# A change to a kernel

A Trainium2 kernel in raw Bass. Each change is traced through the code before it is run; then its result is given, and at the end why.

## The inputs

From the reference program:

~~~python
D_MODEL = 1024
BATCH = 1
SEQ = 256
DEPTH = 2
CONV_DIM = 512
CONV_WIDTH = 3
RET_HEADS = 4
RET_HEAD_DIM = 128
RET_DIM = RET_HEADS * RET_HEAD_DIM
GLA_HEADS = 4
GLA_KEY_HEAD_DIM = 64
GLA_VAL_HEAD_DIM = 128
GLA_KEY_DIM = GLA_HEADS * GLA_KEY_HEAD_DIM
GLA_VAL_DIM = GLA_HEADS * GLA_VAL_HEAD_DIM
GLA_GATE_RANK = 16
GLA_GATE_TAU = 16.0
N_BRANCHES = 3
CHUNK = 64
D_FF = (((8 * D_MODEL + 2) // 3 + 255) // 256) * 256
ROPE_BASE = 10000.0
EPS = 1e-6
IN_COLS = 3 * CONV_DIM + 4 * RET_DIM + 2 * GLA_KEY_DIM + 2 * GLA_VAL_DIM + GLA_GATE_RANK + N_BRANCHES * D_MODEL
GRID_W = 64
CTX_LEN = 256
CONV_K = 31
MLSTM_HEADS = 4
MLSTM_DIM = 1024
MLSTM_HEAD_DIM = MLSTM_DIM // MLSTM_HEADS
MLSTM_CHUNK = 64
M_INIT = -1e30
ATTN_HEADS = 8
ATTN_KV_HEADS = 2
ATTN_GROUP = ATTN_HEADS // ATTN_KV_HEADS
ATTN_HEAD_DIM = 64
ATTN_DIM = ATTN_HEADS * ATTN_HEAD_DIM
KV_DIM = ATTN_KV_HEADS * ATTN_HEAD_DIM
Q_BLOCK = 128
ROPE_THETA = 10000.0
D_FF_2 = 2816
FFN_CONV_K = 3
N_BRANCH = 3
def setup_inputs(seed=0):
    out = dict(first_inputs(seed))
    for name, value in second_inputs(seed + 1).items():
        if name != "x":
            out[name + "_2"] = value
    return out
def setup_inputs(seed=0):
    import zlib
    import numpy as np
    out = dict(_drawn_inputs(seed))
    spreads = {}
    factors = {'ada_b_2': 4.141,
     'norm1_w_2': 8.0,
     'norm2_w_2': 8.0,
     'branch_gate_b_2': 8.0,
     'conv_dw_b_2': 8.0,
     'conv_ln_w_2': 8.0,
     'conv_ln_b_2': 8.0,
     'mlstm_norm_w_2': 8.0,
     'q_norm_w_2': 8.0,
     'k_norm_w_2': 8.0,
     'ffn_conv_b_2': 8.0}
    for name, (base, spread) in spreads.items():
        noise = np.random.default_rng([zlib.crc32(name.encode()), seed]).standard_normal(out[name].shape)
        drawn = base * np.exp(spread * noise) if base else spread * noise
        out[name] = jnp.asarray(drawn.astype(out[name].dtype))
    for name, factor in factors.items():
        out[name] = (out[name] * factor).astype(out[name].dtype)
    return out
~~~

## The kernel

This version passes the check below. Parts that the changes do not touch are left out, as marked.

~~~python
import numpy as np
import concourse.bass as bass
from concourse import mybir
from concourse.alu_op_type import AluOpType as ALU
F32 = mybir.dt.float32
F32R = mybir.dt.float32r
I32 = mybir.dt.int32
ACT = mybir.ActivationFunctionType
AX_X = mybir.AxisListType.X
P = 128
D = 1024
KD = D // P
SEQ = 256
T2 = 2 * SEQ
X_PIECES = 4
CTX, LAT = (0, SEQ), (SEQ, T2)
DEPTH = 2
EPS = 1e-6
CONV = 512
RH, RD = 4, 128
GH, GK, GV = 4, 64, 128
GTAU = 16.0
RANK = 16
FF = 2816
NFF = FF // P
# ... lines 26 to 29 left out
AH, AKV, AD = 8, 2, 64
AG = AH // AKV
# ... lines 32 to 35 left out
UNIT = 8
RAW, SPLIT = 3, 4
# ... lines 38 to 61 stand in the diff
        self.k = len(rows)
        self.wide = len(cols) // P
def span(start, n=P):
    return list(range(start, start + n))
def stream_tiles():
    full = list(range(KD))
    out = []
    def put(name, array, layer, cols, rows=None):
        out.append(Tile(name, array, layer, full if rows is None else rows, cols))
# ... lines 71 to 106 left out
        for step, i in mixer2(l):
# ... lines 108 to 147 left out
    return sum(len(att_steps(i)) for i in range(l))
# ... lines 149 to 211 left out
TILES = stream_tiles()
N_BLOCKS = sum(t.k * t.wide for t in TILES)
N_UNITS = N_BLOCKS // UNIT
assert N_BLOCKS % UNIT == 0
def pack_weights(inputs):
    stream = np.zeros((ADA_UNITS + N_UNITS, P, UNIT * P), np.float32)
    blocks = stream.reshape(-1, P, UNIT, P)
    n = 0
    def put(block):
        nonlocal n
        blocks[n // UNIT, :, n % UNIT, :block.shape[1]] = block
        n += 1
# ... lines 224 to 229 left out
    for t in TILES:
        w = inputs[t.array][t.layer]
        if t.array == "w_attn_out_2":
            order = [r for j in range(AG) for r in span(j * AD, AD) + span((j + AG) * AD, AD)]
# ... lines 234 to 241 left out
    at, out = 0, {}
    def put(name, n):
        nonlocal at
        out[name] = (at, n)
        at += n
# ... lines 247 to 276 left out
    for key, (at, n) in VEC.items():
# ... lines 278 to 287 left out
        elif name in ("q_norm_w_2", "k_norm_w_2"):
# ... lines 289 to 295 left out
for _name, _n in CONST_PARTS:
# ... lines 297 to 301 left out
    def at(name):
        return c[:, CONST[name][0]:CONST[name][0] + CONST[name][1]]
# ... lines 304 to 340 left out
class Expect:
    def __init__(self, engine):
        self.engine, self.seen = engine, {}
    def need(self, sem, more=1):
        self.seen[sem.name] = self.seen.get(sem.name, 0) + more
        self.engine.wait_ge(sem, self.seen[sem.name])
    def later(self, sem, more):
        self.seen[sem.name] = self.seen.get(sem.name, 0) + more
# ... lines 349 to 351 left out
        self.engine, self.sem, self.n = engine, sem, 0
    def do(self, instruction):
        instruction.then_inc(self.sem, 1)
        self.n += 1
        return self.n
    def settle(self, n=None):
        self.engine.wait_ge(self.sem, self.n if n is None else n)
class Place:
    def __init__(self):
        self.first_out, self.first_block, self.outs = [], [], []
# ... lines 362 to 372 left out
        for i, t in enumerate(TILES):
            b0, b1 = self.first_block[i], self.first_block[i] + t.k * t.wide
            for u in range(b0 // UNIT, (b1 - 1) // UNIT + 1):
                last = UNIT * (u + 1) - 1
                if b0 <= last < b1:
                    if t.wide == 2 or last == b1 - 1:
                        self.free[u] = ("tile", self.first_out[i] + self.outs[i])
                    else:
# ... lines 381 to 386 stand in the diff
        def __init__(self, start, size):
            self.at, self.end = start, start + size
        def put(self, name, shape, dtype=F32):
            size = 4 * int(np.prod(shape[1:]))
            size += -size % 32
            assert self.at + size <= self.end, (name, self.at + size - self.end)
            assert name not in names
            names.add(name)
            t = nc.alloc_sbuf_tensor_at(name, shape, dtype, offset=self.at)
            self.at += size
            return t
        def view(self):
            return Region(self.at, self.end - self.at)
        def part(self, size):
# ... lines 401 to 407 left out
    mod = sbuf.put("mod", [P, DEPTH, 6 * KD, 2])
    gain = sbuf.put("gain", [P, 2, KD, 2])
    silu_c = sbuf.put("silu_c", [P, KD, 2])
    eps = sbuf.put("eps", [P, 1])
    raw = sbuf.put("raw", [P, RAW, UNIT * P])
# ... lines 413 to 424 left out
    work = R0.view().put("work", [P, KD, T2])
    mix = R1.view().put("mix", [P, KD, T2])
    e = RE.view()
    dec = e.put("dec", [P, RH, 3 * P])
    gmask = e.put("gmask", [P, len(GLA_LEVELS) + 1, P], I32)
    cos1 = e.put("cos1", [P, SEQ])
# ... lines 431 to 437 stand in the diff
    k_dec = e.put("k_dec", [P, 2, SEQ])
    zrow = e.put("zrow", [P, SEQ + 2])
    r = R0.view()
    rq_raw = r.put("rq_raw", [P, RH, 2, SEQ])
    rqk = r.put("rqk", [P, RH, 2, SEQ])
    r = R0.view()
# ... lines 444 to 460 left out
    spare_hi = nc.alloc_sbuf_tensor_at("spare_hi", [P, KD, T2], F32, offset=at_h_hi)
    spare_lo = nc.alloc_sbuf_tensor_at("spare_lo", [P, KD, T2], F32, offset=at_h_lo)
# ... lines 463 to 472 stand in the diff
    rv = r.put("rv", [P, 2, RH * RD])
    gv = r.put("gv", [P, 2, GH * GV])
    o_ret = r.put("o_ret", [P, RH, SEQ])
    o_gla = r.put("o_gla", [P, GH, SEQ])
    gqk = r.put("gqk", [P, 2, 2, SEQ])
    r = RY.view()
    hid_hi = r.put("hid_hi", [P, NFF, SEQ], F32R)
    hid_lo = r.put("hid_lo", [P, NFF, SEQ], F32R)
# ... lines 481 to 530 left out
    def v_(name, l, i=0, n=1):
        return vec[:, VEC[name, l][0] + i:VEC[name, l][0] + i + n]
    ident, ones = c_("ident"), c_("ones")
# ... lines 534 to 540 left out
    LIN, STAT, X = banks[0:2], banks[2], banks[3:8]
    def sem(name):
        return nc.alloc_semaphore(name)
# ... lines 544 to 550 stand in the diff
    unit_used = sem("unit_used")
    tile_done = sem("tile_done")
# ... lines 553 to 555 left out
        sem(n) for n in ("ctx_loaded", "vec_loaded", "ones_loaded", "cst_loaded", "tables_loaded", "stored")]
    trig_args, trig_done = [
        sem(n) for n in ("trig_args", "trig_done")]
    eps_ready, half_ready, silu_c_ready = [
        sem(n) for n in ("eps_ready", "half_ready", "silu_c_ready")]
# ... lines 561 to 563 left out
        sem(n) for n in ("sq_ready", "stat_ready", "std_ready")]
    norm_rows, hi_done, h_ready = [
        sem(n) for n in ("norm_rows", "hi_done", "h_ready")]
    rot_done, qk_ready = [
        sem(n) for n in ("rot_done", "qk_ready")]
    score_done, ret_a_ready, ret_o_done, ret_o_out = [
        sem(n) for n in ("score_done", "ret_a_ready", "ret_o_done", "ret_o_out")]
    logit_done, logit_out, logit_ln = [
        sem(n) for n in ("logit_done", "logit_out", "logit_ln")]
    lev_diff, lev_exp, lev_rows, lev_done, lev_taken = [
        sem(n) for n in ("lev_diff", "lev_exp", "lev_rows", "lev_done", "lev_taken")]
    gla_o_done, gla_o_out = [
        sem(n) for n in ("gla_o_done", "gla_o_out")]
    conv_used = sem("conv_used")
    mean_done, centred = [
        sem(n) for n in ("mean_done", "centred")]
    y_rows, y_hi_done, y_ready = [
        sem(n) for n in ("y_rows", "y_hi_done", "y_ready")]
    merge_used, merged_rows, merged_hi, merged_ready = [
        sem(n) for n in ("merge_used", "merged_rows", "merged_hi", "merged_ready")]
    ff_rows, ff_hi, ff_ready = [
        sem(n) for n in ("ff_rows", "ff_hi", "ff_ready")]
    cin_used, cy_ready, ln_rows = [
        sem(n) for n in ("cin_used", "cy_ready", "ln_rows")]
    aq_scaled, aq_rot, aq_ready = [
        sem(n) for n in ("aq_scaled", "aq_rot", "aq_ready")]
    av_turned, av_out = [
        sem(n) for n in ("av_turned", "av_out")]
    a_score, a_neg, a_exp, a_prob = [
        sem(n) for n in ("a_score", "a_neg", "a_exp", "a_prob")]
    a_turned, a_pt, a_o_done, a_o_hi, a_o_out = [
        sem(n) for n in ("a_turned", "a_pt", "a_o_done", "a_o_hi", "a_o_out")]
    mg_turned, pre_ready, lsg_ln, lsg_ready = [
        sem(n) for n in ("mg_turned", "pre_ready", "lsg_ln", "lsg_ready")]
    fsum_done, gcol_ready, rows_turned, rows_ready = [
        sem(n) for n in ("fsum_done", "gcol_ready", "rows_turned", "rows_ready")]
    m_score, m_score_out, mx_done = [
        sem(n) for n in ("m_score", "m_score_out", "mx_done")]
    w_arg, w_exp, w_ready, m_acc = [
        sem(n) for n in ("w_arg", "w_exp", "w_ready", "m_acc")]
    em_in, em_out, m_taken, head_done = [
        sem(n) for n in ("em_in", "em_out", "m_taken", "head_done")]
    merge2_used = sem("merge2_used")
    up_zero, fc_rows, fc_gate = [
        sem(n) for n in ("up_zero", "fc_rows", "fc_gate")]
    ff2_rows, ff2_hi, ff2_ready = [
        sem(n) for n in ("ff2_rows", "ff2_hi", "ff2_ready")]
    dve_chain, act_chain = [
        sem(n) for n in ("dve_chain", "act_chain")]
# ... lines 613 to 625 left out
    with nc.Block() as block:
        @block.sync
        def _(sp):
            for i in range(X_PIECES):
                tiles = slice(i * KD // X_PIECES, (i + 1) * KD // X_PIECES)
                sp.dma_start(xs[:, tiles, SEQ:T2], x_in[:, tiles, :]).then_inc(x_loaded[i], 16)
# ... lines 632 to 653 stand in the diff
            sp.wait_ge(stored, 16 * KD)
        @block.gpsimd
        def _(pool):
            step = RAW * SPLIT
            def low_part(unit, ordinal):
                pool.wait_ge(hi_ready, ordinal)
                nc.gpsimd.tensor_tensor(w_lo[:, unit % SPLIT, :], raw[:, unit % RAW, :], w_hi[:, unit % SPLIT, :],
                                        ALU.subtract).then_inc(lo_ready, 1)
# ... lines 662 to 667 left out
        def _(pe):
            E = Expect(pe)
            at = {"tile": 0, "unit": -1, "stat": 0, "rows": 0}
            def wait_unit(u):
                if u > at["unit"]:
                    pe.wait_ge(lo_ready, u + 1)
# ... lines 674 to 678 left out
            def product(x_hi, x_lo, c0, c1, count=1, fresh=None, late=None):
                for i_tile in range(count):
                    t, n, b = TILES[at["tile"]], PLACE.first_out[at["tile"]], PLACE.first_block[at["tile"]]
                    acc = bank_of(n)[:, c0:c1]
                    for k in range(t.k):
                        wait_unit((b + k) // UNIT)
                        slot, i = (b + k) // UNIT % SPLIT, (b + k) % UNIT
                        wh, wl = w_hi[:, slot, i * P:(i + 1) * P], w_lo[:, slot, i * P:(i + 1) * P]
                        if late and late[1] == k:
                            E.need(late[0])
                        if fresh and i_tile == 0:
                            E.need(fresh)
                        nc.tensor.matmul(acc, wh, x_hi[:, k, c0:c1], start=k == 0, stop=False)
                        nc.tensor.matmul(acc, wh, x_lo[:, k, c0:c1], start=False, stop=False)
                        last = nc.tensor.matmul(acc, wl, x_hi[:, k, c0:c1], start=False, stop=k == t.k - 1)
                        if k == t.k - 1:
                            last.then_inc(tile_done, 1)
                        elif i == UNIT - 1:
                            last.then_inc(unit_used, 1)
                    at["tile"] += 1
            def values(first, count=1):
                for _ in range(count):
                    t, n, b = TILES[at["tile"]], PLACE.first_out[at["tile"]], PLACE.first_block[at["tile"]]
                    for i in range(PLACE.outs[at["tile"]]):
                        acc = bank_of(n + i)[:, 0:2 * P]
# ... lines 704 to 713 left out
            def row_sum(i, n, row, c0, c1, weights=ones):
                E.need(sq_ready)
                if i == 0:
                    if at["stat"]:
                        E.need(std_ready)
                    at["stat"] += 1
                last = nc.tensor.matmul(STAT[:, c0:c1], weights, row, start=i == 0, stop=i == n - 1)
                if i == n - 1:
                    last.then_inc(stat_ready, 1)
            def norm_sum(k, c0, c1):
                row_sum(k, KD, work[:, k, c0:c1], c0, c1)
            def norm_sums(c0, c1):
                for k in range(KD):
                    norm_sum(k, c0, c1)
# ... lines 728 to 749 stand in the diff
                    if step in ("g", "r", "c", "rg", "gr"):
                        n = {"g": 5, "r": 2, "c": 3, "rg": RH, "gr": GH}[step]
                        product(h_hi, h_lo, c0, c1, n, fresh=h_ready if step == "g" else None)
                    elif step in ("rv", "gv"):
                        values(c0)
                    elif step == "diag" or step == "take":
                        if step == "take":
                            E.need(lev_rows)
                            E.need(lev_taken)
# ... lines 759 to 765 stand in the diff
                            k = gqk[rows, 1, h // 2, :] if step == "diag" else k_dec[rows, h // 2, :]
                            bank = X[1 + h % 2]
# ... lines 768 to 790 left out
                    elif step == "score":
# ... lines 792 to 794 left out
                        else:
                            pe.wait_ge(ret_a_ready, RH * l + i)
# ... lines 797 to 799 left out
                    elif step == "mix":
                        pe.wait_ge(tile_out, outs["rv"])
                        pe.wait_ge(ret_a_ready, RH * l + i + 1)
                        if i:
                            pe.wait_ge(ret_o_out, RH * l + i)
# ... lines 805 to 808 left out
                    elif step == "mean":
                        pe.wait_ge(ret_o_out, RH * (l + 1))
# ... lines 811 to 813 left out
                    elif step == "gout":
                        E.need(lev_taken)
                        pe.wait_ge(tile_out, outs["gv"])
                        for h in range(GH):
                            if h:
                                pe.wait_ge(gla_o_out, GH * l + h)
# ... lines 820 to 824 left out
                    elif step == "norm":
                        row_sum(0, 1, o_sq[:, i, :], 0, T2)
                    outs[step] = outs[step, i] = PLACE.first_out[at["tile"]]
                for b in range(3):
                    E.need(y_ready)
                    for f in range(KD):
                        product(h_hi, h_lo, c0, c1)
# ... lines 832 to 848 stand in the diff
                if l == 0:
                    norm_sums(0, T2)
                steps, before = att_steps(l), att_before(l)
                outs = {}
                for step, i in mixer2(l):
# ... lines 854 to 978 left out
                    elif step == "acc":
# ... lines 980 to 988 left out
                        for j in range(3):
                            acc = X[3] if j == 0 else X[j - 1]
# ... lines 991 to 1001 left out
                for half in range(2):
                    product(h_hi, h_lo, c0, T2, 2 * FF_HALF, fresh=None if half else h_ready)
                    if half == 0 or l == DEPTH - 1:
                        product(hid2_hi, hid2_lo, c0, T2, KD, fresh=ff2_ready)
                    else:
                        projected(hid2_hi, hid2_lo, c0, T2, (0, T2), fresh=ff2_ready)
        @block.scalar
# ... lines 1009 to 1015 stand in the diff
                    act.wait_ge(raw_loaded[n % RAW], 16 * (n // RAW + 1))
                    if n >= SPLIT:
                        kind, count = PLACE.free[n - SPLIT]
                        act.wait_ge(tile_done if kind == "tile" else unit_used, count)
                    nc.scalar.activation(w_hi[:, n % SPLIT, :], raw[:, n % RAW, :], ACT.Copy).then_inc(hi_ready, 1)
                    at["unit"] += 1
            def next_tile():
                i = at["tile"]
                first, t = PLACE.first_block[i], TILES[i]
# ... lines 1025 to 1028 left out
            def take(dst, c0, c1, func=ACT.Copy, scale=1.0, bias=0.0):
# ... lines 1030 to 1034 left out
                nc.scalar.activation(dst, src, func, bias=bias, scale=scale).then_inc(tile_out, 1)
# ... lines 1036 to 1041 left out
            def square(k, src, c0, c1, done):
                nc.scalar.activation(work[:, k, c0:c1], src[:, k, c0:c1], ACT.Square).then_inc(done, 1)
# ... lines 1044 to 1055 left out
            def split_norm(c0, c1):
                for k in range(KD):
                    E.need(norm_rows)
                    nc.scalar.activation(h_hi[:, k, c0:c1], work[:, k, c0:c1], ACT.Copy).then_inc(hi_done, 1)
            def split_shifted(n, l, c0):
                for k in range(KD):
                    E.need(norm_rows)
                    for i in range(c0 // SEQ, 2):
                        part = slice(i * SEQ, (i + 1) * SEQ)
                        last = nc.scalar.activation(h_hi[:, k, part], work[:, k, part], ACT.Identity,
                                                    bias=mod[:, l, 3 * n * KD + k, i:i + 1])
                    last.then_inc(hi_done, 1)
            def take_rows(x0, x1):
                c0, c1 = LAT
                for f in range(KD + 1):
                    if f < KD:
                        take(mix[:, f, c0:c1], x0, x1)
                    if f:
                        act.wait_ge(tile_out, E.seen[tile_done.name] - (f < KD))
                        square(f - 1, mix, c0, c1, sq_tile)
            def take_update(c0, c1, next_norm):
                for f in range(KD + 1):
                    if f < KD:
                        take(mix[:, f, c0:c1], c0, c1)
                    if f and next_norm:
# ... lines 1081 to 1097 stand in the diff
                root(c0, c1, D)
                split_through(0)
                split_norm(c0, c1)
                def split_y(b, rows):
                    E.need(y_rows)
                    nc.scalar.activation(y1_hi[:, b, :], rows, ACT.Copy).then_inc(y_hi_done, 1)
                def square_heads(o, i):
                    nc.scalar.activation(o_sq[:, i, :], o[:, 2 * i:2 * i + 2, :], ACT.Square).then_inc(sq_ready, 1)
                for step, i in MIX1:
# ... lines 1107 to 1129 left out
                    elif step == "logit":
                        act.wait_ge(vec_loaded, 16)
                        E.need(logit_done)
                        for j in range(2):
                            last = nc.scalar.activation(logit[:, j, :], X[0][:, j * SEQ:(j + 1) * SEQ], ACT.Identity,
                                                        bias=v_("gla_b_a", l, j))
# ... lines 1136 to 1141 left out
                        nc.scalar.activation(gdec[:, :, :], gdec[:, :, :], ACT.Ln, bias=1.0).then_inc(logit_ln, 1)
                        if l == 0:
# ... lines 1144 to 1147 left out
                            nc.scalar.activation(silu_c[:, :, :], vec[:, at_c:at_c + 2 * KD], ACT.Silu)\
                                .then_inc(silu_c_ready, 1)
# ... lines 1150 to 1158 left out
                    elif step == "gout":
                        for h in range(GH):
                            E.need(gla_o_done)
                            nc.scalar.activation(o_gla[:, h, :], X[4][:, 0:SEQ], ACT.Copy).then_inc(gla_o_out, 1)
                    elif step == "norm":
                        E.need(centred)
                        square_heads(o_ret, i)
                        root(0, T2, RD)
# ... lines 1167 to 1176 stand in the diff
                for b in range(3):
                    for f in range(KD):
# ... lines 1179 to 1190 left out
                            if f == 1:
                                square_heads(o_gla, 1)
# ... lines 1193 to 1199 stand in the diff
                squares_of_x(c0, c1)
                root(c0, c1, D)
                split_norm(c0, c1)
                for t in range(NFF):
                    take(ff_g[:, t % 2, :], c0, c1, ACT.Silu)
                    take(ff_u[:, t % 2, :], c0, c1)
# ... lines 1206 to 1217 stand in the diff
                c0 = 0 if l < DEPTH - 1 else SEQ
                cols = slice(c0, T2)
                if l == 0:
                    squares_of_x(0, T2)
                root(0, T2, D)
                split_shifted(0, l, 0)
                steps, before = att_steps(l), att_before(l)
                outs = {}
                for step, i in mixer2(l):
# ... lines 1227 to 1275 left out
                    elif step == "gturn":
# ... lines 1277 to 1281 left out
                        nc.scalar.activation(lsg[:, :, :], lsg[:, :, :], ACT.Ln, bias=1.0).then_inc(lsg_ln, 1)
                    elif step == "att":
                        if i < len(steps):
                            keys = steps[i][3]
                            E.need(a_neg)
                            nc.scalar.activation(p_sb[:, i % 2, 0:keys], X[i % 2][:, 0:keys], ACT.Exp,
                                                 bias=a_stat[:, i % 2, 1:2], scale=AD ** -0.5,
# ... lines 1289 to 1295 left out
                        if i >= 2 and steps[i - 2][2] == 1:
                            q, j, _, _ = steps[i - 2]
# ... lines 1298 to 1308 left out
                    elif (step, i) == ("ln", 2):
                        for t in range(4):
                            E.need(ln_rows)
                            C.do(nc.scalar.activation(cy[:, t, cols], cy[:, t, cols], ACT.Silu,
                                                      bias=v_("conv_ln_b_2", l, t), scale=v_("conv_ln_w_2", l, t)))
# ... lines 1314 to 1345 left out
                for f in range(KD):
                    E.need(merged_rows)
                    nc.scalar.activation(h_hi[:, f, cols], mix[:, f, cols], ACT.Copy).then_inc(merged_hi, 1)
# ... lines 1349 to 1352 left out
                first = c0 // SEQ
# ... lines 1354 to 1370 left out
        def _(dve):
# ... lines 1372 to 1374 left out
            MUL, ADD, SUB = ALU.mult, ALU.add, ALU.subtract
# ... lines 1376 to 1400 left out
            added = {}
# ... lines 1402 to 1417 left out
            def rotation_angles():
# ... lines 1419 to 1425 left out
                for dst, quarter in ((ang2, 0.25), (ang, 0.0)):
# ... lines 1427 to 1435 left out
                    if quarter:
                        C.do(V.tensor_scalar(dst[:, :], dst[:, :], float(np.pi / 2), None, ADD))
                        C.settle()
                    last = V.tensor_scalar(dst[:, :], dst[:, :], 3.1415925, -3.1415925, ALU.min, ALU.max)
# ... lines 1440 to 1467 stand in the diff
            c0, c1 = LAT
            for l in range(DEPTH):
# ... lines 1470 to 1477 stand in the diff
                    return gmask[:, level, :].unsqueeze(1).unsqueeze(1).to_broadcast([P, 2, 2, P])
                def blocks_of(bank):
                    return bank[:, :].rearrange("p (h j n) -> p h j n", h=2, j=2)
                def head_norm(o, i, name):
# ... lines 1482 to 1486 left out
                    for h in (2 * i, 2 * i + 1):
                        gate = (silu_r if o is o_ret else silu_g)[:, h, :]
                        V.tensor_tensor(o[:, h, :], o[:, h, :], gate, MUL).then_inc(y_rows, 1)
# ... lines 1490 to 1495 left out
                for step, i in MIX1:
                    if step in ("g", "r", "rv", "gv", "c", "rg", "gr"):
                        n = {"g": 5, "r": 2, "rv": 2, "gv": 2, "c": 3, "rg": RH, "gr": GH}[step]
# ... lines 1499 to 1504 stand in the diff
                        for odd in range(2):
# ... lines 1506 to 1512 left out
                    elif step == "rot":
# ... lines 1514 to 1523 left out
                        V.tensor_tensor(rqk[:, i, :, :], rqk[:, i, :, :], rq_raw[:, i, :, :], ADD).then_inc(qk_ready, 1)
# ... lines 1525 to 1562 left out
                    elif step == "conv":
# ... lines 1564 to 1577 left out
                        V.tensor_copy(y1_hi[:, i, :], y).then_inc(conv_used, 1)
# ... lines 1579 to 1584 left out
                    elif step == "mean":
                        for j in range(2):
                            E.need(mean_done)
                            two = o_ret[:, 2 * j:2 * j + 2, :]
                            V.scalar_tensor_tensor(two, X[3 * j][:, :].rearrange("p (a n) -> p a n", a=2), -1.0 / RD, two,
                                                   MUL, ADD).then_inc(centred, 1)
                        due = E.seen[mean_done.name]
                        dve.wait_ge(centred, due)
                    elif step == "norm":
                        dve.wait_ge(tile_out, outs["rg"])
# ... lines 1595 to 1601 stand in the diff
                for b in range(3):
                    for f in range(KD):
                        E.need(tile_out, 2)
                        g, y, p = gate1[:, f % 2, :], branch1[:, f % 2, :], prod1[:, f % 2, :]
                        if b == 0:
                            V.scalar_tensor_tensor(mix[:, f, SEQ:T2], g, 1.0, y, ADD, MUL).then_inc(merge_used, 1)
# ... lines 1608 to 1613 left out
                        else:
                            V.scalar_tensor_tensor(p, g, 1.0, y, ADD, MUL).then_inc(merge_used, 1)
                            dve.wait_ge(merge_used, 3 * KD * l + KD * b + f + 1)
                            last = V.tensor_tensor(mix[:, f, SEQ:T2], mix[:, f, SEQ:T2], p, ADD)
                            if b == 2:
                                last.then_inc(merged_rows, 1)
                                if f:
# ... lines 1621 to 1628 stand in the diff
                add_normed("norm_mix_post", l)
                dve.wait_ge(x_ready, KD * (2 * l + 1))
                norm1("norm_ffn_pre", l)
                for t in range(NFF):
                    E.need(tile_out, 2)
                    if t >= 2:
                        dve.wait_ge(ff_ready, NFF * l + t - 1)
                    V.tensor_tensor(ff_p[:, t % 2, :], ff_g[:, t % 2, :], ff_u[:, t % 2, :], MUL).then_inc(ff_rows, 1)
                    if t:
# ... lines 1638 to 1651 stand in the diff
                for k in range(KD + 2):
                    if k < KD:
                        for i, part in streams:
                            last = V.scalar_tensor_tensor(work[:, k, part], xs[:, k, part], gain[:, n, k, i:i + 1],
                                                          sd[:, part], MUL, MUL)
# ... lines 1657 to 1664 left out
            def add_gated(part_of_mod, l, c0, signal, next_norm):
                for f in range(KD):
                    E.need(tile_out)
                    for i in range(c0 // SEQ, 2):
                        part = slice(i * SEQ, (i + 1) * SEQ)
# ... lines 1670 to 1696 left out
            for l in range(DEPTH):
                c0 = 0 if l < DEPTH - 1 else SEQ
                cols = slice(c0, T2)
                first, ns = c0 // SEQ, 2 - c0 // SEQ
# ... lines 1701 to 1711 left out
                steps, before = att_steps(l), att_before(l)
                outs = {}
                COUNT = {"c": 2, "q": 1, "k": 1, "v": 1, "mg": 1, "mq": 2, "mk": 2, "mv": 4, "mo": 2, "gate": 1, "branch": 1}
                for step, i in mixer2(l):
                    if step in COUNT:
                        outs[step, i] = E.later(tile_out, COUNT[step])
                    elif step == "glu":
                        for j in range(2):
                            dve.wait_ge(tile_out, outs["c", i + j])
                            V.scalar_tensor_tensor(z2[:, j, first:2, PAD:PAD + SEQ], by_stream(cin[:, j, 1, cols]), 1.0,
                                                   by_stream(cin[:, j, 0, cols]), ADD, MUL).then_inc(cin_used, 1)
# ... lines 1723 to 1746 left out
                    elif step == "qrot":
# ... lines 1748 to 1753 left out
                        V.tensor_tensor(x, x, a_rot[:, :], ADD).then_inc(aq_ready, 1)
# ... lines 1755 to 1793 left out
                    elif step == "att":
# ... lines 1795 to 1807 left out
                        if i >= 2 and steps[i - 2][2] == 1:
                            q, j, _, _ = steps[i - 2]
# ... lines 1810 to 1812 left out
                    elif (step, i) == ("ln", 0):
# ... lines 1814 to 1818 left out
                        dve.wait_ge(centred, 2 * DEPTH + l + 1)
# ... lines 1820 to 1828 left out
                    elif step == "merge":
                        b, f = i
                        dve.wait_ge(tile_out, outs["branch", i])
                        g, y = gate_rows(b, f)[:, cols], branch_sb[:, f % 2, cols]
                        if b == 0:
                            V.scalar_tensor_tensor(mix[:, f, cols], g, 1.0, y, ADD, MUL).then_inc(merge2_used, 1)
# ... lines 1835 to 1975 left out
~~~

## The check

Each version is built for the chip and then run in the instruction-level simulator with its race detector on. The run must end, and the outputs must be finite and agree with the reference within bounds. A version can fail by a data race, a semaphore race, a deadlock, NaN or inf, wrong values, a read of memory that it has not written, or a refusal by the build. The simulator fills memory that was never written with NaN and refuses most reads of bytes that still belong to an earlier tile.

## Change 1, to the kernel above

~~~diff
--- before.py
+++ after.py
@@ -38,24 +38,42 @@
 MODS = 6
 ADA_LAYER = MODS * KD
 ADA_UNITS = DEPTH * ADA_LAYER
-ADA_SLOTS = 3
-N_PLACES = 3 * KD + NFF
-ADA_AT, _n = [], 0
-for _i in range(N_PLACES):
-    _more = 0 if 1 <= _i <= 4 or 3 * KD - 2 <= _i < 3 * KD or _i == N_PLACES - 1 else 1
-    if _i < 3 * KD:
-        _more = min(_more, 2 * KD - _n)
-    if _i > 3 * KD and _i % 2 and _n + N_PLACES - 1 - _i < ADA_LAYER:
-        _more = 2
-    _more = min(_more, ADA_LAYER - _n)
-    ADA_AT.append(list(range(_n, _n + _more)))
-    _n += _more
-assert _n == ADA_LAYER
-SUM_AT = {"mix_post": [0], "ffn_pre": [1], "ffn_post": [4], "mix_pre": [5]}
-for _i, _steps in enumerate(ADA_AT):
-    for _s in _steps:
-        if _s % KD == KD - 1 and _s // KD in (2, 3):
-            SUM_AT[_i + 2] = [_s // KD]
+ADA_SLOTS = 6
+ADA_COLS = D // 4
+GATES = list(range(3 * KD))
+POST1, MID1, PRE1 = 3 * KD, 3 * KD + 1, 3 * KD + 2
+FFNS = list(range(3 * KD + 3, 3 * KD + 3 + NFF))
+POST2, MID2, PRE2 = FFNS[-1] + 1, FFNS[-1] + 2, FFNS[-1] + 3
+N_PLACES = PRE2 + 1
+def spread(n, places):
+    out = [0] * N_PLACES
+    for i in range(n):
+        out[places[i * len(places) // n]] += 1
+    return out
+def ada_places(l):
+    counts = spread(14 if l < DEPTH - 1 else 17, GATES[2:])
+    for place, n in ((POST1, 3), (MID1, 5), (PRE1, 6)):
+        counts[place] += n
+    for place, n in enumerate(spread(12 if l < DEPTH - 1 else 17, FFNS[:NFF - 4])):
+        counts[place] += n
+    if l < DEPTH - 1:
+        counts[POST2] += 3
+        counts[MID2] += 5
+    assert sum(counts) == ADA_LAYER
+    at, n = [], l * ADA_LAYER
+    for more in counts:
+        at.append(list(range(n, n + more)))
+        n += more
+    return at
+ADA_AT = [ada_places(_l) for _l in range(DEPTH)]
+ROWS_AT, TURN_AT, MOD_AT = {}, {}, {}
+for _l in range(DEPTH):
+    _places = GATES + FFNS
+    for _place, _units in enumerate(ADA_AT[_l]):
+        for _u in _units:
+            if _u % KD == KD - 1 and _place < POST2:
+                _next = [p for p in _places if p > _place]
+                ROWS_AT[_l, _next[0]] = TURN_AT[_l, _next[1]] = MOD_AT[_l, _next[2]] = _u // KD
 class Tile:
     def __init__(self, name, array, layer, rows, cols):
         self.name, self.array, self.layer, self.rows, self.cols = name, array, layer, rows, cols
@@ -381,6 +399,29 @@
                         ends += 1
                         self.free[u] = ("unit", ends)
 PLACE = Place()
+def load_order():
+    tile_of = {}
+    for i, t in enumerate(TILES):
+        if t.array == "w_in" or t.array in ("w_branch_a", "w_branch_b", "w_branch_c", "w_out") or t.name in ("ffu", "ffd"):
+            tile_of.setdefault((t.layer, t.name), []).append(i)
+    def unit_after(i):
+        return (PLACE.first_block[i] + TILES[i].k * TILES[i].wide - 1) // UNIT - 1
+    order = [(n - RAW - SPLIT, 0, n) for n in range(N_UNITS)]
+    for l in range(DEPTH):
+        def at(place):
+            if place in GATES:
+                return unit_after(tile_of[l, "branch"][place])
+            if place < FFNS[0]:
+                return unit_after(tile_of[l, "out"][KD - 1])
+            if place in FFNS:
+                return unit_after(tile_of[l, "ffu"][place - FFNS[0]])
+            return unit_after(tile_of[l, "ffd"][KD - 1])
+        used = [at(place) for place, units in enumerate(ADA_AT[l]) for _ in units]
+        for i in range(ADA_LAYER):
+            first = at(4) if i % ADA_SLOTS == ADA_SLOTS - 1 else at(0)
+            order.append((used[i - ADA_SLOTS] if i >= ADA_SLOTS else first, 1, l * ADA_LAYER + i))
+    return [(kind, n) for _, kind, n in sorted(order)]
+LOADS = load_order()
 def mixer_stack_kernel(nc, stream, vectors, consts, decay, gla_masks, positions, x_in, ctx_in, out):
     names = set()
     class Region:
@@ -431,7 +472,6 @@
     sin1 = e.put("sin1", [P, SEQ])
     ret_a = e.put("ret_a", [P, 3 * P])
     ga_t = e.put("ga_t", [RANK, SEQ])
-    at_logit = e.view()
     logit = e.put("logit", [P, 2, SEQ])
     gdec = e.put("gdec", [P, 2, SEQ])
     q_dec = e.put("q_dec", [P, 2, SEQ])
@@ -463,10 +503,9 @@
     silu_r, silu_g = spare_hi[:, 0:RH, 0:SEQ], spare_hi[:, RH:RH + GH, 0:SEQ]
     conv_in = spare_lo[:, 0:6, 0:SEQ].rearrange("p (b j) n -> p b j n", b=2)
     conv_y = spare_lo[:, 6:8, 0:SEQ]
-    ada_raw = [spare_lo[:, 0:4, 0:SEQ], spare_lo[:, 4:8, 0:SEQ], spare_hi[:, 0:4, 0:SEQ]]
-    ada_tail = at_logit.put("ada_tail", [P, 4, SEQ])
-    ada_acc = [[mix[:, 0:4, 0:SEQ], mix[:, 4:8, 0:SEQ]],
-               [spare_hi[:, 4:8, 0:SEQ], ada_tail[:, :, :]]]
+    ada_raw = [spare_lo[:, 0:4, 0:SEQ], spare_lo[:, 4:8, 0:SEQ], mix[:, 0:4, 0:SEQ], mix[:, 4:8, 0:SEQ],
+               spare_hi[:, 0:4, 0:SEQ], spare_hi[:, 4:8, 0:SEQ]]
+    ada_rows = zrow[:, 0:ADA_COLS]
     r = RY.view()
     y1_hi = r.put("y1_hi", [P, 12, SEQ], F32R)
     y1_lo = r.put("y1_lo", [P, 12, SEQ], F32R)
@@ -544,7 +583,8 @@
     raw_loaded = [sem(f"raw_loaded{i}") for i in range(RAW)]
     ada_loaded = [sem(f"ada_loaded{i}") for i in range(ADA_SLOTS)]
     ada_used = sem("ada_used")
-    ada_summed = sem("ada_summed")
+    ada_rows_out = sem("ada_rows_out")
+    ada_turned = sem("ada_turned")
     mod_ready = sem("mod_ready")
     hi_ready = sem("hi_ready")
     lo_ready = sem("lo_ready")
@@ -632,22 +672,31 @@
                 if i == 0:
                     sp.dma_start(ones, consts[:, 0:P]).then_inc(ones_loaded, 16)
             sp.dma_start(vec[:, :], vectors).then_inc(vec_loaded, 16)
-            def load(slot, unit):
-                sp.dma_start(raw[:, slot, :], stream[unit]).then_inc(raw_loaded[slot], 16)
-            for slot in range(RAW):
-                load(slot, ADA_UNITS + slot)
+            def load(unit):
+                if unit >= RAW:
+                    sp.wait_ge(lo_ready, unit - RAW + 1)
+                sp.dma_start(raw[:, unit % RAW, :], stream[ADA_UNITS + unit]).then_inc(raw_loaded[unit % RAW], 16)
+            def load_modulation(unit):
+                l, i, slot = unit // ADA_LAYER, unit % ADA_LAYER, unit % ADA_SLOTS
+                if i >= ADA_SLOTS:
+                    sp.wait_ge(ada_used, unit - ADA_SLOTS + 1)
+                else:
+                    sp.wait_ge(y_rows, 2 * RH * l + (RH if slot < ADA_SLOTS - 1 else 2 * RH))
+                    sp.wait_ge(gla_o_out, GH * (l + 1))
+                sp.dma_start(ada_raw[slot], stream[unit].rearrange("p (a n) -> p a n", n=SEQ))\
+                    .then_inc(ada_loaded[slot], 16)
+            for unit in range(RAW):
+                load(unit)
             sp.dma_start(cst[:, P:], consts[:, P:]).then_inc(cst_loaded, 16)
             sp.dma_start(dec[:, :, :], decay.rearrange("p (h n) -> p h n", h=RH)).then_inc(tables_loaded, 16)
             sp.dma_start(gmask[:, :, :], gla_masks.rearrange("p (h n) -> p h n", n=P)).then_inc(tables_loaded, 16)
             sp.dma_start(pos_i[:, :], positions).then_inc(tables_loaded, 16)
             sp.dma_start(xs[:, :, 0:SEQ], ctx_in).then_inc(ctx_loaded, 16)
-            with sp.Fori(1, N_UNITS // RAW) as i:
-                for slot in range(RAW):
-                    sp.wait_ge(lo_ready, i * RAW + (slot - RAW + 1))
-                    load(slot, i * RAW + (ADA_UNITS + slot))
-            for unit in range(N_UNITS // RAW * RAW, N_UNITS):
-                sp.wait_ge(lo_ready, unit - RAW + 1)
-                load(unit % RAW, ADA_UNITS + unit)
+            for kind, n in LOADS:
+                if kind:
+                    load_modulation(n)
+                elif n >= RAW:
+                    load(n)
             for k in range(KD):
                 sp.wait_ge(x_ready, 4 * DEPTH * KD - KD + k + 1)
                 sp.dma_start(out[:, k, :], xs[:, k, SEQ:T2]).then_inc(stored, 16)
@@ -728,22 +777,37 @@
             def projected(x_hi, x_lo, c0, c1, cols, fresh):
                 product(x_hi, x_lo, c0, c1, KD, fresh=fresh)
                 row_sum(0, 1, work[:, 0, cols[0]:cols[1]], *cols)
-            def sum_modulation(l, place):
-                for part in SUM_AT.get(place, []):
-                    pe.wait_ge(ada_used, l * ADA_LAYER + KD * (part + 1))
-                    for i in range(KD):
-                        for s in range(2):
-                            c = 2 * (KD * part + i) + s
-                            acc = ada_acc[part % 2][s]
-                            last = nc.tensor.matmul(X[2][:, c:c + 1], acc[:, i // 2, i % 2 * P:(i % 2 + 1) * P],
-                                                    ones[:, 0:1], start=True, stop=True)
-                    last.then_inc(ada_summed, 1)
+            def modulation_unit(unit):
+                part, k, slot = unit // KD, unit % KD, unit % ADA_SLOTS
+                acc = X[1 + part % 3]
+                pe.wait_ge(ada_loaded[slot], 16 * (unit // ADA_SLOTS + 1))
+                if unit == 0:
+                    pe.wait_ge(silu_c_ready, 1)
+                if k == 0 and part >= 3:
+                    pe.wait_ge(ada_rows_out, part - 2)
+                for j in range(4):
+                    last = nc.tensor.matmul(acc[32 * j:32 * j + 2, 0:ADA_COLS], silu_c[:, k, :], ada_raw[slot][:, j, :],
+                                            start=k == 0, stop=k == KD - 1)
+                last.then_inc(ada_used, 1)
+            def turn_modulation(part):
+                pe.wait_ge(ada_rows_out, part + 1)
+                pe.wait_ge(gla_o_out, GH * (part // MODS + 1))
+                if part:
+                    pe.wait_ge(mod_ready, part)
+                for j in range(2):
+                    last = nc.tensor.transpose(X[4][:, j * P:(j + 1) * P], ada_rows[:, j * P:(j + 1) * P], ident)
+                last.then_inc(ada_turned, 1)
+            def modulation_at(l, place):
+                for unit in ADA_AT[l][place]:
+                    modulation_unit(unit)
+                if (l, place) in TURN_AT:
+                    turn_modulation(TURN_AT[l, place])
             pe.wait_ge(ones_loaded, 16)
             c0, c1 = LAT
             for l in range(DEPTH):
                 norm_sums(c0, c1)
                 if l:
-                    sum_modulation(l - 1, "mix_pre")
+                    modulation_at(l - 1, PRE2)
                 pe.wait_ge(cst_loaded, 16)
                 outs = {}
                 for step, i in MIX1:
@@ -759,7 +823,7 @@
                         else:
                             pe.wait_ge(tile_out, outs["g"])
                             if l:
-                                pe.wait_ge(mod_ready, l)
+                                turn_modulation(MODS * l - 1)
                         for h in range(GH):
                             rows = slice(GK * (h % 2), GK * (h % 2) + GK)
                             q = gqk[rows, 0, h // 2, :] if step == "diag" else q_dec[rows, h // 2, :]
@@ -832,17 +896,20 @@
                         product(y1_hi[:, 4 * b:4 * b + 4, :], y1_lo[:, 4 * b:4 * b + 4, :], 0, SEQ)
                         if b == 0 and f in (1, 3):
                             row_sum(0, 1, o_sq[:, f // 2, :], 0, T2)
-                projected(y1_hi, y1_lo, 0, SEQ, LAT, fresh=merged_ready)
-                sum_modulation(l, "mix_post")
+                        modulation_at(l, KD * b + f)
+                product(y1_hi, y1_lo, 0, SEQ, KD, fresh=merged_ready)
+                modulation_at(l, POST1)
+                row_sum(0, 1, work[:, 0, c0:c1], c0, c1)
+                modulation_at(l, MID1)
                 norm_sums(c0, c1)
-                sum_modulation(l, "ffn_pre")
+                modulation_at(l, PRE1)
                 for t in range(NFF):
                     product(h_hi, h_lo, c0, c1, 2, fresh=None if t else h_ready)
-                    sum_modulation(l, 3 * KD + t)
-                projected(hid_hi, hid_lo, 0, SEQ, LAT, ff_ready)
-                sum_modulation(l, "ffn_post")
-                if l == DEPTH - 1:
-                    sum_modulation(l, "mix_pre")
+                    modulation_at(l, FFNS[t])
+                product(hid_hi, hid_lo, 0, SEQ, KD, fresh=ff_ready)
+                modulation_at(l, POST2)
+                row_sum(0, 1, work[:, 0, c0:c1], c0, c1)
+                modulation_at(l, MID2)
             for l in range(DEPTH):
                 c0 = 0 if l < DEPTH - 1 else SEQ
                 cols = slice(c0, T2)
@@ -1009,7 +1076,7 @@
         def _(act):
             E = Expect(act)
             C = Chain(act, act_chain)
-            at = {"tile": 0, "unit": 0, "ada": 0}
+            at = {"tile": 0, "unit": 0}
             def split_through(u):
                 while at["unit"] <= min(u, N_UNITS - 1):
                     n = at["unit"]
@@ -1081,17 +1148,6 @@
                         E.need(x_ready)
                         square(f - 1, xs, c0, c1, sq_tile)
             E.need(eps_ready)
-            def load_modulation(unit, l):
-                if unit < (l + 1) * ADA_LAYER:
-                    if unit >= ADA_SLOTS:
-                        act.wait_ge(ada_used, unit - ADA_SLOTS + 1)
-                    act.dma_start(ada_raw[unit % ADA_SLOTS], stream[unit].rearrange("p (a n) -> p a n", n=SEQ))\
-                        .then_inc(ada_loaded[unit % ADA_SLOTS], 16)
-            def load_at(l, place):
-                added = sum(len(steps) for steps in ADA_AT[:place])
-                while at["ada"] <= l * ADA_LAYER + added + 2:
-                    load_modulation(at["ada"], l)
-                    at["ada"] += 1
             c0, c1 = LAT
             for l in range(DEPTH):
                 squares_of_x(c0, c1, updated=l > 0)
@@ -1167,10 +1223,6 @@
                     elif step == "split":
                         for j in range(2):
                             split_y(4 + 2 * i + j, o_ret[:, 2 * i + j, :])
-                at["ada"] = l * ADA_LAYER + 2
-                for i in range(2):
-                    load_modulation(l * ADA_LAYER + i, l)
-                act.wait_ge(gla_o_out, GH * (l + 1))
                 def merged(f):
                     E.need(merged_rows)
                     nc.scalar.activation(y1_hi[:, f, :], mix[:, f, c0:c1], ACT.Copy).then_inc(merged_hi, 1)
@@ -1193,7 +1245,6 @@
                         elif b == 0 and f in (2, 4):
                             for j in range(2):
                                 split_y(8 + f - 2 + j, o_gla[:, f - 2 + j, :])
-                        load_at(l, KD * b + f)
                 merged(KD - 1)
                 take_rows(0, SEQ)
                 root(c0, c1, D)
@@ -1206,12 +1257,11 @@
                     if t >= 1:
                         E.need(ff_rows)
                         nc.scalar.activation(hid_hi[:, t - 1, :], ff_p[:, (t - 1) % 2, :], ACT.Copy).then_inc(ff_hi, 1)
-                    load_at(l, 3 * KD + t)
                 E.need(ff_rows)
                 nc.scalar.activation(hid_hi[:, NFF - 1, :], ff_p[:, (NFF - 1) % 2, :], ACT.Copy).then_inc(ff_hi, 1)
                 take_rows(0, SEQ)
                 root(c0, c1, D)
-            act.wait_ge(mod_ready, DEPTH)
+            act.wait_ge(mod_ready, MODS * DEPTH)
             act.wait_ge(ctx_loaded, 16)
             act.wait_ge(half_ready, 1)
             for l in range(DEPTH):
@@ -1440,28 +1490,21 @@
                     if quarter:
                         C.do(last)
                 last.then_inc(trig_args, 1)
-            summed = {}
-            def add_modulation(l, step):
-                unit = l * ADA_LAYER + step
-                k = step % KD
-                dve.wait_ge(ada_loaded[unit % ADA_SLOTS], 16 * (unit // ADA_SLOTS + 1))
-                if k == 0 and unit >= 2 * KD:
-                    dve.wait_ge(ada_summed, unit // KD - 1)
-                for s in range(2):
-                    acc, c = ada_acc[step // KD % 2][s], silu_c[:, k, s:s + 1]
-                    if k == 0:
-                        last = V.tensor_scalar(acc, ada_raw[unit % ADA_SLOTS], c, None, MUL)
-                    else:
-                        C.settle(summed[0]) if s == 0 else dve.wait_ge(ada_used, unit)
-                        last = V.scalar_tensor_tensor(acc, ada_raw[unit % ADA_SLOTS], c, acc, MUL, ADD)
-                    if s == 0:
-                        summed[0] = C.do(last)
-                last.then_inc(ada_used, 1)
-            def modulation(l):
-                dve.wait_ge(ada_summed, MODS * (l + 1))
-                V.tensor_tensor(mod[:, l, :, :], X[2][:, 0:2 * MODS * KD].rearrange("p (i s) -> p i s", s=2),
-                                v_("ada_b_2", l, 0, MODS * KD).unsqueeze(2).to_broadcast([P, MODS * KD, 2]), ADD)\
+            def take_modulation(part):
+                dve.wait_ge(ada_used, KD * (part + 1))
+                V.tensor_copy(ada_rows, X[1 + part % 3][:, 0:ADA_COLS]).then_inc(ada_rows_out, 1)
+            def add_modulation(part):
+                l, i = part // MODS, part % MODS * KD
+                dve.wait_ge(ada_turned, part + 1)
+                turned = X[4][:, 0:2 * P].rearrange("p (c j r) -> p j c r", c=2, j=4)[:, :, :, 0:2]
+                bias = v_("ada_b_2", l, i, KD).rearrange("p (j c) -> p j c", c=2).unsqueeze(3).to_broadcast([P, 4, 2, 2])
+                V.tensor_tensor(mod[:, l, i:i + KD, :].rearrange("p (j c) s -> p j c s", c=2), turned, bias, ADD)\
                     .then_inc(mod_ready, 1)
+            def modulation_at(l, place):
+                if (l, place) in ROWS_AT:
+                    take_modulation(ROWS_AT[l, place])
+                if (l, place) in MOD_AT:
+                    add_modulation(MOD_AT[l, place])
             for i in range(X_PIECES):
                 dve.wait_ge(x_loaded[i], 16)
             dve.wait_ge(vec_loaded, 16)
@@ -1470,8 +1513,6 @@
                 if l:
                     dve.wait_ge(x_ready, 2 * KD * l)
                 norm1("norm_mix_pre", l)
-                if l:
-                    modulation(l - 1)
                 both = [P, 2, SEQ]
                 outs = {}
                 def pairs(level):
@@ -1499,6 +1540,9 @@
                         outs[step] = outs[step, i] = E.later(tile_out, n)
                     elif step == "diag":
                         dve.wait_ge(tables_loaded, 16 * 3)
+                        if l:
+                            take_modulation(MODS * l - 1)
+                            add_modulation(MODS * l - 1)
                         C.do(V.memset(g_acc[:, :, :, :], 0.0))
                         C.settle()
                         E.need(lev_done)
@@ -1595,7 +1639,6 @@
                         head_norm(o_ret, i, "ret_gn_w")
                     elif step == "split":
                         head_low(o_ret, i, 4)
-                dve.wait_ge(silu_c_ready, 1)
                 def merged_low(f):
                     E.need(merged_hi)
                     V.tensor_tensor(y1_lo[:, f, :], mix[:, f, SEQ:T2], y1_hi[:, f, :], SUB).then_inc(merged_ready, 1)
@@ -1621,8 +1664,7 @@
                                     merged_low(f - 1)
                             else:
                                 written = C.do(last)
-                        for step in ADA_AT[KD * b + f]:
-                            add_modulation(l, step)
+                        modulation_at(l, KD * b + f)
                         if b == 1:
                             C.settle(written)
                 merged_low(KD - 1)
@@ -1638,14 +1680,12 @@
                         dve.wait_ge(ff_hi, NFF * l + t)
                         V.tensor_tensor(hid_lo[:, t - 1, :], ff_p[:, (t - 1) % 2, :], hid_hi[:, t - 1, :], SUB)\
                             .then_inc(ff_ready, 1)
-                    for step in ADA_AT[3 * KD + t]:
-                        add_modulation(l, step)
+                    modulation_at(l, FFNS[t])
                 dve.wait_ge(ff_hi, NFF * (l + 1))
                 V.tensor_tensor(hid_lo[:, NFF - 1, :], ff_p[:, (NFF - 1) % 2, :], hid_hi[:, NFF - 1, :], SUB)\
                     .then_inc(ff_ready, 1)
                 add_normed("norm_ffn_post", l)
-            modulation(DEPTH - 1)
-            dve.wait_ge(mod_ready, DEPTH)
+            dve.wait_ge(mod_ready, MODS * DEPTH)
             def norm2(n, l, c0):
                 inverse_root(c0, T2)
                 streams = [(i, slice(i * SEQ, (i + 1) * SEQ)) for i in range(c0 // SEQ, 2)]
~~~

### Trace

Step 1, the diff by hunk.
- Constants: ADA_SLOTS goes from 3 to 6. Places become 24 gates, POST1=24, MID1=25, PRE1=26, FFNS=27..48, POST2=49, MID2=50, PRE2=51. ADA_AT is per layer; ROWS_AT, TURN_AT and MOD_AT are dicts keyed (layer, place).
- `load_order`: one static order for all loads on the sync queue.
- `ada_tail` and `ada_acc` go. `ada_raw` has six slots in spare_lo, mix and spare_hi; `ada_rows = zrow[:, 0:ADA_COLS]`.
- Semaphores: `ada_summed` goes; `ada_rows_out` and `ada_turned` come.
- sync: `load` and `load_modulation` replace the `Fori`.
- PE: `modulation_unit` into X[1..3], `turn_modulation` into X[4], both called by place.
- ACT: its modulation loads and their waits go; the last wait is for 12.
- DVE: `take_modulation` copies PSUM to zrow; `add_modulation` writes mod.

Step 2, shapes. A unit's product is `silu_c[:, k, :]` [128,2] against `ada_raw[slot][:, j, :]` [128,256], giving `acc[32*j:32*j+2, 0:256]`, 1 KiB of a 2 KiB bank. The Trainium skill's tensor-engine page allows output starts 0, 32, 64 and 96 as column tiles, and its PSUM page clears written-bits per bank and quadrant, so the four groups with `start=k == 0` do not disturb each other. Legal.

Step 3, index mapping. Row 32j+s, column 128c+p is model column 256j+128c+p, that is, block 2j+c. After the two transposes X[4][p, 128c+32j+s] holds it. `"p (c j r) -> p j c r"` with c=2, j=4, r=32, cut to 0:2, gives [P,4,2,2]; the destination and bias use `(j c)`. The removed code also read block i at `i // 2, i % 2 * P`. The mapping agrees.

Step 4: does the copy of all 128 partitions read PSUM that was never written? The blocks in X[1] and X[2] cover `bank[:, :]`, and the mean reads `X[3 * j][:, :]`, so X[3] is whole too. Those uses come before the branches. The extra rows are stale but finite, and `0:2` drops them after the transpose.

Step 5, layer 0 counts. `spread(14, GATES[2:])` puts unit i at place 2 + i*22//14: unit 0 at 2, unit 7 at 2+11=13, unit 13 at 2+20=22. Then `for place, n in ((POST1, 3), (MID1, 5), (PRE1, 6))` gives units 14,15,16 at 24, units 17..21 at 25, units 22..27 at 26. The FFN takes 12: unit 28 at 27, 29 at 28, 30 at 30, 31 at 31, on to unit 39. POST2 has 40..42 and MID2 43..47. The sum is 48, so the assert holds.

Step 6, the dicts for layer 0. The loop takes each unit with u%8==7 and `_next = [p for p in _places if p > _place]`, where `_places = GATES + FFNS` has no 24, 25 or 26.
- u=7 at 13: ROWS 14, TURN 15, MOD 16, part 0.
- u=15 at 24: next places are 27, 28, 29, part 1.
- u=23 at 26: next places are also 27, 28, 29, part 2.
Do parts 1 and 2 share keys? `ROWS_AT[_l, _next[0]] = TURN_AT[_l, _next[1]] = MOD_AT[_l, _next[2]] = _u // KD` stores one number per key, so the second assignment replaces 1 by 2 in all three dicts. Part 1 is then in none of them.
- u=31 at 31: ROWS 32, TURN 33, MOD 34, part 3.

Step 7: is part 1 handled elsewhere? The only other call of `take_modulation` is `take_modulation(MODS * l - 1)` in "diag" of layer 1, which is part 5. POST1, MID1 and PRE1 on PE run only units there, and DVE has no call at those places. So nothing takes part 1.

Step 8, semaphore run in layer 0.
- Place 14, DVE: take(0) waits ada_used>=8, then ada_rows_out=1.
- Place 15, PE: turn(0) waits ada_rows_out>=1 and gla_o_out>=4; ada_turned=1.
- Place 16, DVE: add(0) waits ada_turned>=1; mod_ready=1.
- POST1 to PRE1, PE: units 14..27. Unit 24 starts part 3 and waits ada_rows_out>=1, which is met.
- Place 27, DVE: take(2) waits ada_used>=24, met; ada_rows_out=2.
- Place 28, PE: unit 29, then turn(2) with `pe.wait_ge(ada_rows_out, part + 1)`, which asks for 3. The value is 2. It would next wait `mod_ready` >= 2, which has only 1.

Step 9: can a later increment reach 3? The next one is take(3) by DVE at place 32. DVE at place 29 first does `E.need(tile_out, 2)` for t=2. Those tiles need PE products of t=2, which stand behind PE's wait at t=1. Even past that, add(2) at place 29 waits ada_turned>=3. PE waits for DVE and DVE for PE: the cycle is closed on every schedule. It is in static program order, so no timing opens it.

Step 10, layer 1 for comparison. 17 units lie in the gates; u=63 (local 15) is at place 2+15*22//17=21, with ROWS 22, TURN 23, MOD 27. Local 23 lies in MID1 (20..24), with ROWS 27, TURN 28, MOD 29. No keys collide there. The fault is layer 0's alone, and the run does not reach layer 1.

Step 11, could something fail earlier? Loads: slots 0..4 wait y_rows>=4 and slot 5 waits 8, with gla_o_out>=4; slots 4 and 5 cover silu_r and silu_g, whose last readers `V.tensor_tensor(o[:, h, :], o[:, h, :], gate, MUL).then_inc(y_rows, 1)` increment y_rows. Reuse waits `ada_used` >= unit-5, the increment of the unit that last read the slot. Each slot has its own load semaphore, with one load in flight. The X[1] and X[2] readers precede PE's lev_taken wait in "gout"; X[3]'s precede sq_ready through ACT's wait on centred.

Step 12, zrow. take(0) overwrites zrow[:, 0:256] at place 14, after layer 0's mixer. Whether layer 1's conv clears its padding again lies in lines left out. That would matter only after the stall.

Step 13, weighing. The shapes, the mapping and the slot reuse close. The lost dict entry for part 1 leaves ada_rows_out at 2 against a wait for 3, on every schedule, in layer 0's first FFN. The forecast is a deadlock with PE stopped in `turn_modulation(2)` and DVE waiting for tiles behind it; the zrow question is met later, if at all.

Verdict before the run: it deadlocks (chance of passing: 3 in 100).

### Result

The version deadlocked.

~~~text
DeadlockException: Deadlock detected!
simulate(): machine quiescent with 7 timeline(s) still parked — deadlock:
  Core 0: DVE waits for ACT, ACT waits for PE, PE waits for DVE.
  The program has branches, so an instruction said to be still to come may never run.
  Core 0: DVE is stuck at I-26114 (EventSemaphore, just before kernel.py:1678): tile_out (Sem117) is 101 and must be >= 103. ACT I-21378 (Activation, kernel.py:1102) would add 1, but ACT is stuck at it; 538 more instructions would add to it.
  Core 0: ACT is stuck at I-21378 (Activation, kernel.py:1102): tile_done (Sem116) is 101 and must be >= 102. PE I-4411 (Matmult, kernel.py:742) would add 1, but comes 27 instructions after I-4383, where PE is stuck; 538 more instructions would add to it.
  Core 0: PE is stuck at I-4383 (EventSemaphore, just before kernel.py:798): ada_rows_out (Sem110) is 2 and must be >= 3. DVE I-26136 (TensorCopy, kernel.py:1495) would add 1, but comes 13 instructions after I-26114, where DVE is stuck; 8 more instructions would add to it.
  Core 0: SP is stuck at I-419 (DMACopy, kernel.py:678): lo_ready (Sem114) is 93 and must be >= 94. PL I-1629 (TensorTensor, kernel.py:709) adds 1 on each pass of its loop, and PL is stuck in that loop at I-1665; 11 more instructions would add to it.
  Core 0: PL is stuck at I-1665 (TensorTensor, kernel.py:709): hi_ready (Sem113) is 93 and must be >= 94. ACT I-21381 (Activation, kernel.py:1087) would add 1, but comes 2 instructions after I-21378, where ACT is stuck; 530 more instructions would add to it.
~~~

## Trying a fix

Steps 6 to 9 found it: parts 1 and 2 share keys 27, 28 and 29, so part 1 is never taken. The message agrees: PE asks for 3 of `ada_rows_out` and has 2, while DVE waits for `tile_out` 103 at 101. The repair gives each part rows after the previous turn. That also separates layer 1's `TURN_AT` and `ROWS_AT` at place 28.

~~~diff
--- before.py
+++ after.py
@@ -70,8 +70,10 @@
 for _l in range(DEPTH):
     _places = GATES + FFNS
+    _turned = -1
     for _place, _units in enumerate(ADA_AT[_l]):
         for _u in _units:
             if _u % KD == KD - 1 and _place < POST2:
-                _next = [p for p in _places if p > _place]
+                _next = [p for p in _places if p > max(_place, _turned)]
+                _turned = _next[1]
                 ROWS_AT[_l, _next[0]] = TURN_AT[_l, _next[1]] = MOD_AT[_l, _next[2]] = _u // KD
 class Tile:
~~~

Layer 0's part 1 gets 27, 28, 29 and part 2 gets 29, 30, 31; part 3 stays at 32. In layer 1 part 3 moves to 29, 30, 31, so `zrow` is rewritten only after part 2 was turned. Every count then has its increment in order. The risk is what the stall hid: conv padding in `zrow`, and bank X[3] before layer 1's "diag", both resting on lines left out. Chance of passing: 73 in 100.

The patched version passed the check.

The run confirms that no part is lost and that the race detector found none; the patched version was not run on a chip. It cures the fault: every part is now taken once, parts 0 to 4 of layer 0 and all six of layer 1 at a place of their own, and layer 0's part 5 in "diag" as before. Part 2's take in layer 0 moves from place 27 to 29 and layer 1's part 3 from 28 to 29. `take_modulation` still has no wait of its own on `ada_turned`.

## Why change 1 failed

The rule comes from the code: `ada_rows_out` counts takes, yet `turn_modulation` waits for `part + 1`, so a wait numbered by part needs every earlier part taken. Before the change, `SUM_AT` gave each part a key of its own.

A chip would hang too (not run): the count cannot be met in program order, and the Trainium skill's hang page lists unsatisfiable semaphore waits as a cause.

The trace in hindsight. The forecast was right. Steps 6 and 8 decided it and hold. The message's 8 further increments after the next fit nine remaining takes out of eleven.

Step 10 stopped at local unit 23. Layer 1's local unit 31 falls at place 27, so its ROWS was 28, where PE turns part 8. `take_modulation(9)` waits only for `ada_used` 80, reached at place 27, so it could overwrite `ada_rows` under those transposes: a likely race, not run. The patched version moves that take to place 29. There DVE first waits for the tiles of t=2, whose products follow the transposes on PE; `ada_used` alone would not give that order.

Step 12's zrow doubt rested on left-out lines; the patched version keeps `ada_rows` in zrow and passes. Step 11's last reader orders also rest partly on left-out lines.

To carry over. When a schedule table maps items to the next allowed place, list the keys of every item around skipped places. If the table holds one value per key, two items with one key lose an entry, and a wait that takes the item's number as the count of items done then comes up one short. Check also that a shared staging buffer's next write follows the previous item's last read.
